# A change to a kernel

A Trainium2 kernel in Tile for eight cores. Each change is traced through the code before it is run; then its result is given, and at the end why.

## The inputs

From the reference program:

~~~python
D_MODEL = 1024
BATCH = 1
SEQ = 4096
DEPTH = 1
CHUNK = 64
N_LEFT_CHUNKS = 8
BAND = (N_LEFT_CHUNKS + 1) * CHUNK
MIX_WIDTH = D_MODEL
ATTN_WIDTH = MIX_WIDTH // 2
HEAD_DIM = 64
N_HEADS = ATTN_WIDTH // HEAD_DIM
REL_CLIP = 256
POOL_WIDTH = MIX_WIDTH - ATTN_WIDTH
POOL_WINDOWS = (2, 4, 8, 16)
N_POOL_GROUPS = len(POOL_WINDOWS)
POOL_GROUP = POOL_WIDTH // N_POOL_GROUPS
IN_WIDTH = 3 * ATTN_WIDTH + POOL_WIDTH + MIX_WIDTH
EPS = 1e-6
NEG_INF = -1e30
kernel_name = "hybrid_chunk_attn_pool_block"
_drawn_inputs = setup_float32
def setup_float32(seed: int = 0) -> dict:
    key = jax.random.key(0)
    ks = jax.random.split(key, 12)
    f32 = jnp.float32
    x = jax.random.normal(ks[0], (BATCH, SEQ, D_MODEL), f32)
    c = jax.random.normal(ks[1], (BATCH, D_MODEL), f32)
    norm_g = 1.0 + 0.02 * jax.random.normal(ks[2], (DEPTH, D_MODEL), f32)
    w_ada = 0.5 * D_MODEL ** -0.5 * jax.random.normal(ks[3], (DEPTH, D_MODEL, 3 * D_MODEL), f32)
    b_ada = 0.02 * jax.random.normal(ks[4], (DEPTH, 3 * D_MODEL), f32)
    w_in = D_MODEL ** -0.5 * jax.random.normal(ks[5], (DEPTH, D_MODEL, IN_WIDTH), f32)
    q_norm_g = 1.0 + 0.02 * jax.random.normal(ks[6], (DEPTH, HEAD_DIM), f32)
    k_norm_g = 1.0 + 0.02 * jax.random.normal(ks[7], (DEPTH, HEAD_DIM), f32)
    rel_bias = 0.5 * jax.random.normal(ks[8], (DEPTH, N_HEADS, 2 * REL_CLIP + 1), f32)
    w_pool = POOL_GROUP ** -0.5 * jax.random.normal(ks[9], (DEPTH, N_POOL_GROUPS, POOL_GROUP, POOL_GROUP), f32)
    pool_scale = 1.0 + 0.02 * jax.random.normal(ks[10], (DEPTH, POOL_WIDTH), f32)
    w_out = MIX_WIDTH ** -0.5 * jax.random.normal(ks[11], (DEPTH, MIX_WIDTH, D_MODEL), f32)
    return {"x": x, "c": c, "norm_g": norm_g, "w_ada": w_ada, "b_ada": b_ada,
            "w_in": w_in, "q_norm_g": q_norm_g, "k_norm_g": k_norm_g,
            "rel_bias": rel_bias, "w_pool": w_pool, "pool_scale": pool_scale,
            "w_out": w_out}
def setup_float32(seed=0):
    import zlib
    import numpy as np
    out = dict(_drawn_inputs(seed))
    spreads = {}
    factors = {'norm_g': 7.117,
     'b_ada': 3.612,
     'q_norm_g': 8.0,
     'k_norm_g': 8.0,
     'rel_bias': 6.399,
     'pool_scale': 8.0}
    for name, (base, spread) in spreads.items():
        noise = np.random.default_rng([zlib.crc32(name.encode()), seed]).standard_normal(out[name].shape)
        drawn = base * np.exp(spread * noise) if base else spread * noise
        out[name] = __import__('jax').numpy.asarray(drawn.astype(out[name].dtype))
    for name, factor in factors.items():
        out[name] = (out[name] * factor).astype(out[name].dtype)
    return out
def setup_inputs():
    return {k: jnp.asarray(v).astype(jnp.bfloat16) for k, v in setup_float32(0).items()}
~~~

## The kernel

This version passes the check below.

~~~python
import ml_dtypes
import numpy as np
import concourse.bass as bass
from concourse import mybir
from concourse.libnrt import (
    PhysicalAddress,
    get_dma_mask_from_physical,
    logical_to_physical_core_id,
)
from concourse.masks import make_identity
BF = mybir.dt.bfloat16
F32 = mybir.dt.float32
ACT = mybir.ActivationFunctionType
ALU = mybir.AluOpType
AX = mybir.AxisListType
POOL = mybir.EngineType.Pool
SP = mybir.EngineType.SP
N_ARMS = 512
WINDOWS = (2, 4, 8, 16)
EPS = 1e-6
MASKED = -1e30
def input_shard_spec():
    every = ("core_a", "core_b", "hbm")
    return {
        "x": (None, every, None),
        "w_ada": (None, None, every),
        "b_ada": (None, every),
    }
def _band_tables():
    s = np.arange(128)[:, None]
    t = np.arange(128)[None, :]
    t16 = np.arange(16)[None, :]
    body = np.zeros((128, 4, 128), np.float32)
    first = np.zeros((128, 4, 128), np.float32)
    prev = np.zeros((128, 4, 16), np.float32)
    for g, w in enumerate(WINDOWS):
        inside = (s <= t) & (s > t - w)
        body[:, g] = inside / w - (s == t)
        first[:, g] = inside / np.minimum(t + 1, w) - (s == t)
        prev[:, g] = ((s - 128) > (t16 - w)) / w
    flat = lambda a: a.reshape(128, -1)
    ordinary = np.concatenate([flat(body), flat(prev), np.zeros((128, 2))], axis=1)
    rank0 = np.concatenate(
        [flat(first), flat(prev) * 0, np.full((128, 2), MASKED)], axis=1
    )
    per_rank = np.stack([rank0] + [ordinary] * 7)
    return per_rank.astype(ml_dtypes.bfloat16), ordinary.astype(ml_dtypes.bfloat16)
def _targets(arm):
    rank = arm.logical % 8
    base = arm.logical - rank
    phys = [
        logical_to_physical_core_id(base + r, arm.node_id_4 & 1, trn_type="TRN2")
        for r in range(8)
    ]
    return rank, phys
def _engines(phys, src, dst):
    return get_dma_mask_from_physical(phys[src], phys[dst])
def kernel(tc, ins, outs):
    nc = tc.nc
    out = outs[0]
    x, w_in, w_out = ins["x"], ins["w_in"], ins["w_out"]
    per_rank_np, ordinary_np = _band_tables()
    per_rank_tab = nc.inline_tensor(per_rank_np, name="band_first")
    ordinary_tab = nc.inline_tensor(ordinary_np, name="band_rest")
    gate_dram = nc.dram_tensor("gate_row", [8, 128], F32)
    ext_dram = nc.dram_tensor("bias_ext", [8, 768], BF)
    recv = {i: nc.dram_tensor(f"recv{i}", [8, 128, 1024], BF) for i in (2, 3)}
    arm_phys = [logical_to_physical_core_id(r, 0, trn_type="TRN2") for r in range(8)]
    into0 = sum(bin(_engines(arm_phys, r, 0)).count("1") for r in range(1, 8))
    from contextlib import ExitStack
    with ExitStack() as es:
        cst = es.enter_context(tc.tile_pool(name="cst", bufs=1))
        big = es.enter_context(tc.tile_pool(name="big", bufs=1))
        wk = es.enter_context(tc.tile_pool(name="wk", bufs=2))
        sm = es.enter_context(tc.tile_pool(name="sm", bufs=4))
        att = es.enter_context(tc.tile_pool(name="att", bufs=3))
        ps = es.enter_context(tc.psum_pool(name="ps", bufs=1))
        def bank(b, shape=(128, 512), dt=F32):
            return ps.tile(list(shape), dt, name=f"bank{b}", offset=2048 * b)
        PV = 5
        fil_banks = [4, 6, 7]
        def filt(keep=False):
            b = fil_banks.pop(0)
            if not keep:
                fil_banks.append(b)
            return bank(b)
        ident = cst.tile([128, 128], BF, name="ident")
        ident_f = cst.tile([24, 24], F32, name="ident_f")
        flip = cst.tile([128, 128], BF, name="flip")
        warm = cst.tile([128, 512], BF, name="warm")
        c_rows = cst.tile([8, 128], BF, name="c_rows")
        g_rows = cst.tile([8, 128], BF, name="g_rows")
        stage = cst.tile([8, 128], BF, name="stage")
        cz = cst.tile([128, 8, 9], BF, name="cz")
        gcol = cst.tile([128, 8], F32, name="gcol")
        flag = cst.tile([128, 1], F32, name="flag")
        cols = cst.tile([128, 8], F32, name="cols")
        wada = cst.tile([128, 8, 384], BF, name="wada", tag="wg")
        bada = cst.tile([3, 128], BF, name="bada")
        modrow = cst.tile([3, 128], F32, name="modrow")
        every = cst.tile([24, 128], F32, name="every")
        eps_t = cst.tile([128, 1], F32, name="eps_t")
        modc = cst.tile([128, 16], F32, name="modc")
        G = cst.tile([128, 8], F32, name="G")
        qg = cst.tile([128, 1], F32, name="qg")
        bandF = cst.tile([128, 578], BF, name="bandF")
        bandR = cst.tile([128, 578], BF, name="bandR")
        ext = cst.tile([8, 768], BF, name="ext")
        rb = cst.tile([8, 513], BF, name="rb")
        wpool = cst.tile([128, 4, 128], BF, name="wpool")
        xt = big.tile([128, 4, 1024], BF, name="xt")
        hT = big.tile([128, 8, 512], BF, name="hT")
        win = big.tile([128, 8, 3072], BF, name="win")
        recv_sb = {i: big.tile([128, 7, 1024], BF, name=f"recv_sb{i}") for i in (0, 1)}
        wout = big.tile([128, 8, 1024], BF, name="wout")
        kvo = big.tile([128, 2, 4, 512], BF, name="kvo")
        kvh = big.tile([128, 2, 4, 512], BF, name="kvh")
        qz = big.tile([128, 4, 2, 512], BF, name="qz")
        szT = big.tile([128, 8, 512], BF, name="szT")
        u = big.tile([128, 4, 512], BF, name="u")
        uh = big.tile([128, 512], BF, name="uh")
        yT = big.tile([128, 8, 512], BF, name="yT")
        bias = big.tile([128, 8, 640], BF, name="bias")
        kTo, vo = kvo[:, 0], kvo[:, 1]
        kTh, vh = kvh[:, 0], kvh[:, 1]
        es.enter_context(tc.manual_schedule())
        nc.scalar.dma_start(out=c_rows[:], in_=ins["c"][0].rearrange("(a p) -> a p", p=128))
        nc.scalar.dma_start(out=bada[:], in_=ins["b_ada"][0].rearrange("(a p) -> a p", p=128))
        nc.scalar.dma_start(out=g_rows[:], in_=ins["norm_g"][0].rearrange("(a p) -> a p", p=128))
        nc.scalar.dma_start(out=rb[:], in_=ins["rel_bias"][0])
        for half in range(2):
            nc.sync.dma_start(out=wada[:, half * 4:half * 4 + 4, :], in_=ins["w_ada"][0, half * 512:half * 512 + 512].rearrange("(k p) c -> p k c", p=128))
        for i in range(4):
            nc.sync.dma_start(out=xt[:, i, :], in_=x[0, i * 128:(i + 1) * 128, :])
        def load_win(c0, k, n, w=512):
            nc.sync.dma_start(
                out=win[:, k:k + n, c0:c0 + w],
                in_=w_in[0, k * 128:(k + n) * 128, c0:c0 + w].rearrange("(k p) c -> p k c", p=128),
            )
        load_win(512, 0, 2)
        nc.vector.memset(warm[:], 0.0)
        nc.vector.memset(eps_t[:], EPS)
        nc.vector.memset(cz[:], 0.0)
        nc.vector.memset(uh[:], 0.0)
        warm_act = sm.tile([128, 1], F32, name="ss")
        nc.scalar.activation(out=warm_act[:], in_=eps_t[:], func=ACT.Sqrt)
        make_identity(nc, ident[:])
        nc.gpsimd.memset(ident_f[:], 0.0)
        make_identity(nc, ident_f[:], nomemset=True)
        shared = [every[:], kvh[:], uh[:]] + [recv[i][:, :, :] for i in (2, 3)] + [recv_sb[i][:] for i in (0, 1)]
        cc = es.enter_context(
            tc.collective(replica_groups=[list(range(8))], shared_outs=shared, sems=10)
        )
        s_mod, s_kv, s_u = cc.sems[0], cc.sems[1], cc.sems[2]
        s_out = cc.sems[3:10]
        nc.gpsimd.memset(flip[:], 0.0)
        nc.gpsimd.affine_select(out=flip[:], in_=flip[:], compare_op=ALU.not_equal, fill=1.0, base=-127, pattern=[[1, 128]], channel_multiplier=1)
        nc.gpsimd.memset(qz[64:128, :, 0, :], 0.0)
        nc.gpsimd.memset(qz[0:64, :, 1, :], 0.0)
        def spin(n):
            w = bank(7)
            for _ in range(n):
                nc.tensor.matmul(w[:], lhsT=warm[:, 0:128], rhs=warm[:], start=True, stop=True)
        spin(6)
        pc = bank(4, (128, 1024), BF)
        nc.tensor.transpose(pc[:, 0:8], c_rows[:], ident[0:8, 0:8])
        for j in range(3):
            nc.vector.tensor_copy(out=cz[:, :, 4 * j], in_=pc[:, 0:8])
        spin(2)
        pm = bank(5)
        for k in range(8):
            for j in range(3):
                nc.tensor.matmul(pm[0:3, 0:128], lhsT=cz[:, k, 3 * j:3 * j + 3], rhs=wada[:, k, j * 128:(j + 1) * 128], start=k == 0 and j == 0, stop=k == 7 and j == 2)
        def rms_stats(i, eng):
            ss = sm.tile([128, 1], F32, name="ss2")
            junk = wk.tile([128, 1024], BF, name="junk", tag="jk")
            if eng == "act":
                nc.scalar.activation(out=junk[:], in_=xt[:, i, :], func=ACT.Square, accum_out=ss[:])
            else:
                nc.vector.tensor_tensor_reduce(out=junk[:], in0=xt[:, i, :], in1=xt[:, i, :], scale=1.0, scalar=0.0, op0=ALU.mult, op1=ALU.add, accum_out=ss[:])
            return ss
        def rms_root(ss):
            sd = sm.tile([128, 1], F32, name="sd")
            nc.scalar.activation(out=sd[:], in_=ss[:], func=ACT.Sqrt, scale=1.0 / 1024, bias=eps_t[:])
            return sd
        def rms_apply(i, sd):
            rs = sm.tile([128, 1], F32, name="rs")
            nc.vector.reciprocal(out=rs[:], in_=sd[:])
            xi = wk.tile([128, 1024], BF, name="xn", tag="xo", bufs=3)
            nc.vector.tensor_scalar(out=xi[:], in0=xt[:, i, :], scalar1=rs[:], scalar2=None, op0=ALU.mult)
            return xi
        xT = [bank(b, (128, 2, 512), BF) for b in range(4)]
        def rms_turn(i, xi):
            for k in range(8):
                nc.tensor.transpose(xT[k // 2][:, k % 2, i * 128:(i + 1) * 128], xi[:, k * 128:(k + 1) * 128], ident[:])
        sd0 = rms_root(rms_stats(0, "act"))
        nc.vector.tensor_tensor(out=modrow[:], in0=pm[0:3, 0:128], in1=bada[:], op=ALU.add)
        nc.vector.memset(win[0:1, 2, 512:513], 0.0)
        inc = cc.remote_dma_broadcast_einops(every[:], modrow[:], remote_sem=s_mod, repeat="R p f -> S (R p) f")
        load_win(512, 2, 2)
        load_win(512, 4, 2)
        load_win(512, 6, 2)
        pg = bank(4, (128, 1024), BF)
        nc.tensor.transpose(pg[:, 0:8], g_rows[:], ident[0:8, 0:8])
        ss1 = rms_stats(1, "dve")
        ss2 = rms_stats(2, "act")
        sd1 = rms_root(ss1)
        sd2 = rms_root(ss2)
        spin(2)
        rms_turn(0, rms_apply(0, sd0))
        rms_turn(1, rms_apply(1, sd1))
        nc.vector.tensor_copy(out=gcol[:], in_=pg[:, 0:8])
        sd3 = rms_root(rms_stats(3, "act"))
        rms_turn(2, rms_apply(2, sd2))
        xi = rms_apply(3, sd3)
        cc.wait_inc(s_mod, inc, acquire=[every[:]])
        pmc = bank(5)
        nc.tensor.transpose(pmc[:, 0:24], every[:], ident_f[:])
        nc.vector.scalar_tensor_tensor(out=G[:], in0=pmc[:, 8:16], scalar=1.0, in1=gcol[:], op0=ALU.add, op1=ALU.mult)
        nc.vector.tensor_copy(out=modc[:], in_=pmc[:, 0:16])
        rms_turn(3, xi)
        for k in range(8):
            src = xT[k // 2][:, k % 2, :]
            if k in (2, 3, 6, 7):
                nc.scalar.activation(out=hT[:, k, :], in_=src, func=ACT.Identity, scale=G[:, k:k + 1], bias=modc[:, k:k + 1])
            else:
                nc.vector.tensor_scalar(out=hT[:, k, :], in0=src, scalar1=G[:, k:k + 1], scalar2=modc[:, k:k + 1], op0=ALU.mult, op1=ALU.add)
        nc.sync.dma_start(out=gate_dram[:, :], in_=every[16:24, :])
        for k in range(0, 8, 4):
            load_win(1024, k, 4)
        nc.sync.dma_start(out=stage[0:4, :], in_=ins["pool_scale"][0].rearrange("(a p) -> a p", p=128))
        for row, name in ((4, "q_norm_g"), (5, "k_norm_g")):
            for half in range(2):
                nc.sync.dma_start(out=stage[row:row + 1, half * 64:(half + 1) * 64], in_=ins[name][:, :])
        nc.gpsimd.tensor_copy(out=ext[:, 0:383], in_=rb[:, 0:1].to_broadcast([8, 383]))
        nc.gpsimd.tensor_copy(out=ext[:, 383:767], in_=rb[:, 0:384])
        nc.gpsimd.memset(ext[:, 767:768], 0.0)
        nc.sync.dma_start(out=ext_dram[:, :], in_=ext[:])
        for k in range(0, 8, 4):
            load_win(0, k, 4)
        pid = nc.sync.partition_id()
        nc.sync.dma_start(out=bandF[:], in_=per_rank_tab[bass.ds(pid, 1), :, :].rearrange("a p c -> (a p) c"))
        nc.sync.dma_start(out=bias[:], in_=bass.AP(ext_dram, 0, [[1, 128], [768, 8], [1, 640]]))
        for k in range(0, 8, 4):
            load_win(1536, k, 4)
        gate_b = cst.tile([128, 1536], F32, name="gate_b", tag="wg")[:, 0:1024]
        nc.sync.dma_start(out=gate_b[:], in_=bass.AP(gate_dram, 0, [[0, 128], [1, 1024]]))
        for k in range(0, 8, 4):
            load_win(2048, k, 4)
        def rows_to_cols(tp, n, reverse, ms=range(4)):
            if not reverse:
                for m in ms:
                    nc.tensor.transpose(tp[:, m * 128:(m + 1) * 128], n[:, m * 128:(m + 1) * 128], ident[:])
                return tp
            for m in ms:
                nc.tensor.matmul(tp[:, m * 128:(m + 1) * 128], lhsT=n[:, m * 128:(m + 1) * 128], rhs=flip[:], start=True, stop=True)
            return tp
        def proj_rows(ps, i, c0, ks=range(8)):
            for k in ks:
                nc.tensor.matmul(ps, lhsT=hT[:, k, i * 128:(i + 1) * 128], rhs=win[:, k, c0:c0 + 512], start=k == 0, stop=k == 7)
        def norm_square(ps):
            sq = wk.tile([128, 512], F32, name="sq", tag="jk")
            nc.scalar.activation(out=sq[:], in_=ps, func=ACT.Square)
            return sq
        def norm_stats(sq):
            ss = sm.tile([128, 8], F32, name="hss")
            nc.vector.tensor_reduce(out=ss[:], in_=sq[:].rearrange("p (h d) -> p h d", d=64), axis=AX.X, op=ALU.add)
            sd = sm.tile([128, 8], F32, name="hsd")
            nc.scalar.activation(out=sd[:], in_=ss[:], func=ACT.Sqrt, scale=1.0 / 64, bias=eps_t[:])
            return sd
        def norm_apply(ps, sd):
            rs = sm.tile([128, 8], F32, name="hrs")
            nc.vector.reciprocal(out=rs[:], in_=sd[:])
            n = wk.tile([128, 512], BF, name="hn")
            nc.vector.tensor_tensor(
                out=n[:].rearrange("p (h d) -> p h d", d=64),
                in0=ps.rearrange("p (h d) -> p h d", d=64),
                in1=rs[:].unsqueeze(2).to_broadcast([128, 8, 64]),
                op=ALU.mult,
            )
            return n
        kp = [bank(4 + i) for i in range(4)]
        for k in range(8):
            for i in range(4):
                nc.tensor.matmul(kp[i][:], lhsT=hT[:, k, i * 128:(i + 1) * 128], rhs=win[:, k, 512:1024], start=k == 0, stop=k == 7)
        def k_out(i, n):
            tp = rows_to_cols(bank(4 + i, (128, 1024), BF), n, False)
            nc.vector.tensor_copy(out=kTo[:, :, i * 128:(i + 1) * 128], in_=tp[:, 0:512].rearrange("p (m t) -> p m t", m=4))
        def do_v(i):
            vp = bank(i)
            proj_rows(vp[:], i, 1024)
            nc.scalar.copy(out=vo[:, i, :], in_=vp[:])
        sd0 = norm_stats(norm_square(kp[0][:]))
        sq1 = norm_square(kp[1][:])
        do_sq2 = lambda: norm_square(kp[2][:])
        sd1 = norm_stats(sq1)
        n0 = norm_apply(kp[0][:], sd0)
        sd2 = norm_stats(do_sq2())
        n1 = norm_apply(kp[1][:], sd1)
        sd3 = norm_stats(norm_square(kp[3][:]))
        do_v(0)
        do_v(1)
        n2 = norm_apply(kp[2][:], sd2)
        k_out(0, n0)
        n3 = norm_apply(kp[3][:], sd3)
        do_v(2)
        k_out(1, n1)
        do_v(3)
        k_out(2, n2)
        k_out(3, n3)
        nc.vector.memset(wout[0:1, 0, 0:1], 0.0)
        def send_next(srcs, dst, sem):
            for arm in tc.SwitchCoreId([POOL], n=N_ARMS):
                rank, phys = _targets(arm)
                to, frm = (rank + 1) % 8, (rank - 1) % 8
                pa = PhysicalAddress.from_phys(phys[to])
                cc.remote_dma_fused([bass.RemoteDMATransfer(
                    dma_engine_mask=_engines(phys, rank, to), srcs=[srcs],
                    dsts=[bass.Dst(dst, rid=arm.pa.rid, pnc=pa.pnc, write_sem=sem.sem)])])
                cc.wait_inc(sem, bin(_engines(phys, frm, rank)).count("1"), acquire=[dst])
        nc.gpsimd.tensor_copy(out=flag[:], in_=bandF[:, 576:577])
        nc.gpsimd.memset(bias[64:128, :, 576:640], MASKED)
        nc.gpsimd.memset(bias[0:64, :, 0:64], MASKED)
        nc.gpsimd.tensor_scalar(out=bias[:, :, 0:128], in0=bias[:, :, 0:128], scalar1=flag[:], scalar2=None, op0=ALU.add)
        nc.gpsimd.tensor_scalar(out=gate_b[:], in0=gate_b[:], scalar1=0.5, scalar2=None, op0=ALU.mult)
        send_next(kvo[:], kvh[:], s_kv)
        nc.sync.dma_start(out=wout[:], in_=w_out[0].rearrange("(k p) c -> p k c", p=128))
        for k in range(0, 8, 4):
            load_win(2560, k, 4)
        nc.sync.dma_start(out=bandR[:], in_=ordinary_tab[:, :])
        nc.sync.dma_start(out=wpool[:], in_=ins["w_pool"][0].rearrange("g i o -> i g o"))
        pcol = bank(3, (128, 1024), BF)
        nc.tensor.transpose(pcol[:, 0:6], stage[0:6, :], ident[0:6, 0:6])
        nc.vector.tensor_copy(out=cols[:, 0:6], in_=pcol[:, 0:6])
        nc.vector.scalar_tensor_tensor(out=qg[:], in0=cols[:, 4:5], scalar=0.125, in1=cols[:, 5:6], op0=ALU.mult, op1=ALU.mult)
        def q_out(i, n):
            tp = rows_to_cols(bank(7 - i), n, True)
            for hh in range(2):
                ps64 = slice(hh * 64, (hh + 1) * 64)
                dst = qz[ps64, :, hh, i * 128:(i + 1) * 128]
                src = tp[ps64, 0:512].rearrange("p (m t) -> p m t", m=4)
                if hh == 0:
                    nc.vector.tensor_scalar(out=dst, in0=src, scalar1=qg[ps64, :], scalar2=None, op0=ALU.mult)
                else:
                    nc.scalar.activation(out=dst, in_=src, func=ACT.Copy, scale=qg[ps64, :])
        qp = {i: bank(7 - i) for i in (3, 2, 1, 0)}
        qs = lambda i: norm_stats(norm_square(qp[i][:]))
        proj_rows(qp[3][:], 3, 0)
        sd3 = qs(3)
        proj_rows(qp[2][:], 2, 0)
        n3 = norm_apply(qp[3][:], sd3)
        sd2 = qs(2)
        q_out(3, n3)
        proj_rows(qp[1][:], 1, 0)
        n2 = norm_apply(qp[2][:], sd2)
        sd1 = qs(1)
        q_out(2, n2)
        proj_rows(qp[0][:], 0, 0)
        n1 = norm_apply(qp[1][:], sd1)
        sd0 = qs(0)
        order = [(i, h) for i in (3, 2, 1, 0) for h in range(8)]
        negm, rsum, pvs, pts, ps_ = {}, {}, {}, {}, {}
        def scores(n):
            i, h = order[n]
            m, hh = divmod(h, 2)
            sps = bank(2 * (n % 2), (128, 1024))
            tok = slice(i * 128, (i + 1) * 128)
            if h == 0:
                negm[i] = sm.tile([128, 8], F32, name="negm")
                rsum[i] = sm.tile([128, 8], F32, name="rsum")
            nh = (4 - i) * 128
            nc.tensor.matmul(sps[:, 512 - nh:512], lhsT=qz[:, m, hh, tok], rhs=kTh[:, m, i * 128:512], start=True, stop=True)
            nc.tensor.matmul(sps[:, 512:512 + (i + 1) * 128], lhsT=qz[:, m, hh, tok], rhs=kTo[:, m, 0:(i + 1) * 128], start=True, stop=True)
            sp = att.tile([128, 640], F32, name="sp", bufs=2)
            nc.vector.tensor_tensor_reduce(
                out=sp[:], in0=sps[:, i * 128:i * 128 + 640], in1=bias[:, h, :], scale=-1.0, scalar=3.0e38,
                op0=ALU.add, op1=ALU.min, accum_out=negm[i][:, h:h + 1])
            if i > 0:
                t = 4 - i
                blk = bias[:, h, t * 128:(t + 1) * 128]
                nc.gpsimd.tensor_scalar(out=blk, in0=blk, scalar1=flag[:], scalar2=None, op0=ALU.add)
            p = att.tile([128, 640], BF, name="p")
            nc.scalar.activation(out=p[:], in_=sp[:], func=ACT.Exp, scale=-1.0, bias=negm[i][:, h:h + 1], accum_out=rsum[i][:, h:h + 1])
            ps_[n] = p
        def turn(n):
            p = ps_.pop(n)
            tp = bank(2 * (n % 2), (128, 1024), BF)
            for t in range(5):
                nc.tensor.transpose(tp[:, t * 128:(t + 1) * 128], p[:, t * 128:(t + 1) * 128], ident[:])
            pt = att.tile([128, 640], BF, name="pt", bufs=2)
            nc.vector.tensor_copy(out=pt[:], in_=tp[:, 0:640])
            pts[n] = pt
        def values(n):
            i, h = order[n]
            if h == 0:
                pvs[i] = bank(PV)
            pt = pts.pop(n)
            for t in range(5):
                w = i + t
                v = vh[:, w, h * 64:(h + 1) * 64] if w < 4 else vo[:, w - 4, h * 64:(h + 1) * 64]
                nc.tensor.matmul(pvs[i][:, h * 64:(h + 1) * 64], lhsT=pt[:, t * 128:(t + 1) * 128], rhs=v, start=t == 0, stop=t == 4)
        a_tiles = {}
        def normalise(i, h0, h1):
            if h0 == 0:
                a_tiles[i] = wk.tile([128, 512], BF, name="a")
            rinv = sm.tile([128, 8], F32, name="rinv")
            nc.vector.reciprocal(out=rinv[:, h0:h1], in_=rsum[i][:, h0:h1])
            nc.vector.tensor_tensor(
                out=a_tiles[i][:, h0 * 64:h1 * 64].rearrange("p (h d) -> p h d", d=64),
                in0=pvs[i][:, h0 * 64:h1 * 64].rearrange("p (h d) -> p h d", d=64),
                in1=rinv[:, h0:h1].unsqueeze(2).to_broadcast([128, h1 - h0, 64]), op=ALU.mult)
        def gated(i, m0, m1):
            tok = slice(i * 128, (i + 1) * 128)
            tp = rows_to_cols(filt(), a_tiles[i], True, range(m0, m1))
            nc.vector.tensor_tensor(
                out=yT[:, m0:m1, tok], in0=tp[:, m0 * 128:m1 * 128].rearrange("p (m t) -> p m t", t=128),
                in1=szT[:, m0:m1, tok], op=ALU.mult)
        later = []
        def flush():
            while later:
                later.pop(0)()
        def fill_u(i):
            ps_u = filt()
            for k in range(0, 8, 2):
                proj_rows(ps_u[:], i, 1536, range(k, k + 2))
                if k == 6:
                    nc.scalar.copy(out=u[:, i, :], in_=ps_u[:])
                yield 2
        def fill_z(g):
            zp = filt()
            c0 = 2048 + g * 128
            for k in range(8):
                nc.tensor.matmul(zp[:], lhsT=win[:, k, c0:c0 + 128], rhs=hT[:, k, :], start=k == 0, stop=k == 7)
                if k == 7:
                    t = wk.tile([128, 512], F32, name="t", tag="jk")
                    nc.scalar.activation(out=t[:], in_=zp[:], func=ACT.Tanh, scale=0.5)
                    later.append(lambda: nc.vector.scalar_tensor_tensor(out=szT[:, g, :], in0=t[:], scalar=1.0, in1=zp[:], op0=ALU.add, op1=ALU.mult))
                if k % 2:
                    yield 2
        mixes = {}
        def fill_mix(g):
            mp = filt()
            ch = slice(g * 128, (g + 1) * 128)
            for i in (3, 2, 1, 0):
                band = bandF if i == 0 else bandR
                before = uh[:, ch] if i == 0 else u[:, i - 1, ch]
                nc.tensor.matmul(mp[:, i * 128:(i + 1) * 128], lhsT=u[:, i, ch], rhs=band[:, g * 128:(g + 1) * 128], start=True, stop=False)
                nc.tensor.matmul(mp[:, i * 128:i * 128 + 16], lhsT=before, rhs=band[:, 512 + g * 16:512 + (g + 1) * 16], start=False, stop=True)
            mixes[g] = wk.tile([128, 512], BF, name="mix")
            nc.scalar.copy(out=mixes[g][:], in_=mp[:])
            yield 1.2
        def fill_pool(g):
            flush()
            yp = filt()
            nc.tensor.matmul(yp[:], lhsT=wpool[:, g, :], rhs=mixes[g][:], start=True, stop=True)
            nc.vector.scalar_tensor_tensor(out=yT[:, 4 + g, :], in0=yp[:], scalar=cols[:, g:g + 1], in1=szT[:, 4 + g, :], op0=ALU.mult, op1=ALU.mult)
            yield 1
        def deliver(i, o, cs, sem):
            tok = slice(i * 128, (i + 1) * 128)
            for arm in tc.SwitchCoreId([POOL, SP], n=N_ARMS):
                rank, phys = _targets(arm)
                if rank == 0:
                    nc.gpsimd.dma_start(out=out[0, tok, cs], in_=o[:, cs])
                    landed = recv[i][1:8, :, cs] if i in recv else recv_sb[i][:, :, cs]
                    cc.wait_inc(sem, into0, acquire=[landed])
                    dst = out[0].rearrange("(r j p) d -> j r p d", r=8, j=4)[i, 1:8, :, cs]
                    if i not in recv:
                        dst = dst.rearrange("r p d -> p r d")
                    nc.sync.dma_start(out=dst, in_=landed)
                else:
                    pa = PhysicalAddress.from_phys(phys[0])
                    there = recv[i][rank][:, cs] if i in recv else recv_sb[i][:, rank - 1, cs]
                    cc.remote_dma(there, o[:, cs], remote_sem=sem, pid=pa.pnc, routing_id=arm.pa.rid, dma_engine_mask=_engines(phys, rank, 0))
        def out_mm(po, i, half, ms, first, last):
            tok = slice(i * 128, (i + 1) * 128)
            for m in ms:
                nc.tensor.matmul(po[:], lhsT=yT[:, m, tok], rhs=wout[:, m, half * 512:(half + 1) * 512], start=first and m == ms[0], stop=last and m == ms[-1])
        def fill_out(i):
            o = wk.tile([128, 1024], BF, name="o", tag="xo", bufs=3)
            for half in range(2):
                cs = slice(half * 512, (half + 1) * 512)
                po = filt()
                out_mm(po, i, half, (4, 5), True, False)
                yield 2
                out_mm(po, i, half, (6, 7), False, False)
                yield 2
                out_mm(po, i, half, (0, 1), False, False)
                yield 2
                out_mm(po, i, half, (2, 3), False, True)
                def fin(po=po, cs=cs, half=half):
                    nc.vector.tensor_tensor(out=o[:, cs], in0=po[:], in1=xt[:, i, cs], op=ALU.add)
                    if half == 1:
                        deliver(i, o, slice(0, 1024), s_out[i])
                later.append(fin)
                yield 2
        last_po = []
        def fill_last():
            for half in range(2):
                last_po.append(filt(keep=True))
                out_mm(last_po[half], 0, half, (4, 5, 6, 7), True, False)
                yield 4
        def chain(*gens):
            for g in gens:
                yield from g
        pace = {3: 5.0, 2: 5.0, 1: 5.0, 0: 3.2}
        fillers = chain(
            fill_u(1), fill_u(0), *[fill_z(g) for g in range(5)], fill_mix(0),
            fill_z(5), fill_pool(0), fill_mix(1), fill_z(6), fill_pool(1), fill_mix(2),
            fill_z(7), fill_pool(2), fill_mix(3), fill_pool(3), fill_out(3), fill_out(2), fill_out(1), fill_last())
        scores(0)
        scores(1)
        u3 = bank(4)
        proj_rows(u3[:], 3, 1536)
        nc.scalar.copy(out=u[:, 3, :], in_=u3[:])
        send_next(u[112:128, 3, :], uh[112:128, :], s_u)
        q_out(1, n1)
        n0 = norm_apply(qp[0][:], sd0)
        for _ in fill_u(2):
            pass
        q_out(0, n0)
        wout_jobs = [(m, half) for m in range(8) for half in range(2)]
        spent, budget = 0.0, 0.0
        for n, (i, h) in enumerate(order):
            turn(n)
            if n > 0:
                values(n - 1)
            if n > 0 and h == 0:
                normalise(i + 1, 0, 8)
            flush()
            if h == (4 if i == 2 else 1) and i < 3:
                gated(i + 1, 0, 4)
            if n < 16:
                m, half = wout_jobs[n]
                w = wout[:, m, half * 512:(half + 1) * 512]
                nc.gpsimd.tensor_tensor(out=w, in0=w, in1=gate_b[:, half * 512:(half + 1) * 512], op=ALU.mult)
            if i == 0 and h == 5:
                normalise(0, 0, 4)
            if i == 0 and h == 6:
                gated(0, 0, 2)
            budget += pace[i]
            placed = n + 2 >= 32
            while spent < budget:
                if not placed and spent >= budget - pace[i] + 3.9:
                    scores(n + 2)
                    placed = True
                spent += next(fillers, 99)
            if not placed:
                scores(n + 2)
        for _ in fillers:
            pass
        flush()
        values(31)
        for half in range(2):
            out_mm(last_po[half], 0, half, (0, 1), False, False)
        normalise(0, 4, 8)
        gated(0, 2, 4)
        o = wk.tile([128, 1024], BF, name="o", tag="xo", bufs=3)
        for half in range(2):
            out_mm(last_po[half], 0, half, (2, 3), False, True)
            for b in range(2):
                cs = slice(half * 512 + b * 256, half * 512 + (b + 1) * 256)
                nc.vector.tensor_tensor(out=o[:, cs], in0=last_po[half][:, b * 256:(b + 1) * 256], in1=xt[:, 0, cs], op=ALU.add)
                deliver(0, o, cs, s_out[(0, 4, 5, 6)[2 * half + b]])
~~~

## The check

Each version is built for the chip and then run in the instruction-level simulator with its race detector on. The run must end, and the outputs must be finite and agree with the reference within bounds. A version can fail by a data race, a semaphore race, a deadlock, NaN or inf, wrong values, a read of memory that it has not written, or a refusal by the build. The simulator fills memory that was never written with NaN and refuses most reads of bytes that still belong to an earlier tile. Tile gives a tile its slot at its first write; tiles of one tag take their slots in the order in which the code first writes them, while other ready work may be reordered; a deadlock over slots is found when the kernel is built.

## Change 1, to the kernel above

~~~diff
--- before.py
+++ after.py
@@ -79,8 +79,9 @@
             return ps.tile(list(shape), dt, name=f"bank{b}", offset=2048 * b)
         PV = 5
         fil_banks = [4, 6, 7]
-        def filt(keep=False):
-            b = fil_banks.pop(0)
+        def filt(only=(4, 6, 7), keep=False):
+            b = next(b for b in fil_banks if b in only)
+            fil_banks.remove(b)
             if not keep:
                 fil_banks.append(b)
             return bank(b)
@@ -350,12 +351,14 @@
         proj_rows(qp[2][:], 2, 0)
         n3 = norm_apply(qp[3][:], sd3)
         sd2 = qs(2)
+        proj_rows(qp[1][:], 1, 0, range(4))
         q_out(3, n3)
-        proj_rows(qp[1][:], 1, 0)
+        proj_rows(qp[1][:], 1, 0, range(4, 8))
         n2 = norm_apply(qp[2][:], sd2)
         sd1 = qs(1)
+        proj_rows(qp[0][:], 0, 0, range(4))
         q_out(2, n2)
-        proj_rows(qp[0][:], 0, 0)
+        proj_rows(qp[0][:], 0, 0, range(4, 8))
         n1 = norm_apply(qp[1][:], sd1)
         sd0 = qs(0)
         order = [(i, h) for i in (3, 2, 1, 0) for h in range(8)]
@@ -426,8 +429,8 @@
                 if k == 6:
                     nc.scalar.copy(out=u[:, i, :], in_=ps_u[:])
                 yield 2
-        def fill_z(g):
-            zp = filt()
+        def fill_z(g, only=(4, 6, 7)):
+            zp = filt(only)
             c0 = 2048 + g * 128
             for k in range(8):
                 nc.tensor.matmul(zp[:], lhsT=win[:, k, c0:c0 + 128], rhs=hT[:, k, :], start=k == 0, stop=k == 7)
@@ -439,7 +442,7 @@
                     yield 2
         mixes = {}
         def fill_mix(g):
-            mp = filt()
+            mp = filt((4,))
             ch = slice(g * 128, (g + 1) * 128)
             for i in (3, 2, 1, 0):
                 band = bandF if i == 0 else bandR
@@ -451,7 +454,7 @@
             yield 1.2
         def fill_pool(g):
             flush()
-            yp = filt()
+            yp = filt((4,))
             nc.tensor.matmul(yp[:], lhsT=wpool[:, g, :], rhs=mixes[g][:], start=True, stop=True)
             nc.vector.scalar_tensor_tensor(out=yT[:, 4 + g, :], in0=yp[:], scalar=cols[:, g:g + 1], in1=szT[:, 4 + g, :], op0=ALU.mult, op1=ALU.mult)
             yield 1
@@ -477,22 +480,20 @@
                 nc.tensor.matmul(po[:], lhsT=yT[:, m, tok], rhs=wout[:, m, half * 512:(half + 1) * 512], start=first and m == ms[0], stop=last and m == ms[-1])
         def fill_out(i):
             o = wk.tile([128, 1024], BF, name="o", tag="xo", bufs=3)
-            for half in range(2):
-                cs = slice(half * 512, (half + 1) * 512)
-                po = filt()
-                out_mm(po, i, half, (4, 5), True, False)
-                yield 2
-                out_mm(po, i, half, (6, 7), False, False)
-                yield 2
-                out_mm(po, i, half, (0, 1), False, False)
-                yield 2
-                out_mm(po, i, half, (2, 3), False, True)
-                def fin(po=po, cs=cs, half=half):
-                    nc.vector.tensor_tensor(out=o[:, cs], in0=po[:], in1=xt[:, i, cs], op=ALU.add)
-                    if half == 1:
-                        deliver(i, o, slice(0, 1024), s_out[i])
-                later.append(fin)
-                yield 2
+            po = [filt(), filt()]
+            for ms in ((4, 5), (6, 7), (0, 1), (2, 3)):
+                if ms == (0, 1):
+                    flush()
+                for half in range(2):
+                    cs = slice(half * 512, (half + 1) * 512)
+                    out_mm(po[half], i, half, ms, ms[0] == 4, ms[0] == 2)
+                    if ms[0] == 2:
+                        t = wk.tile([128, 512], F32, name="t", tag="jk")
+                        nc.scalar.copy(out=t[:], in_=po[half][:])
+                        nc.gpsimd.tensor_tensor(out=o[:, cs], in0=t[:], in1=xt[:, i, cs], op=ALU.add)
+                        if half == 1:
+                            deliver(i, o, slice(0, 1024), s_out[i])
+                    yield 2
         last_po = []
         def fill_last():
             for half in range(2):
@@ -502,21 +503,31 @@
         def chain(*gens):
             for g in gens:
                 yield from g
+        def weave(big, *small):
+            for n, cost in enumerate(big):
+                yield cost
+                if n % 2 == 0 and n // 2 < len(small):
+                    yield from small[n // 2]
         pace = {3: 5.0, 2: 5.0, 1: 5.0, 0: 3.2}
+        zb = (6, 7)
         fillers = chain(
-            fill_u(1), fill_u(0), *[fill_z(g) for g in range(5)], fill_mix(0),
-            fill_z(5), fill_pool(0), fill_mix(1), fill_z(6), fill_pool(1), fill_mix(2),
-            fill_z(7), fill_pool(2), fill_mix(3), fill_pool(3), fill_out(3), fill_out(2), fill_out(1), fill_last())
+            fill_u(1), fill_u(0), *[fill_z(g) for g in range(4)],
+            weave(fill_z(4, zb), fill_mix(0)),
+            weave(fill_z(5, zb), fill_pool(0), fill_mix(1)),
+            weave(fill_z(6, zb), fill_pool(1), fill_mix(2)),
+            weave(fill_z(7, zb), fill_pool(2), fill_mix(3)),
+            fill_pool(3), fill_out(3), fill_out(2), fill_out(1), fill_last())
         scores(0)
         scores(1)
         u3 = bank(4)
         proj_rows(u3[:], 3, 1536)
-        nc.scalar.copy(out=u[:, 3, :], in_=u3[:])
+        nc.vector.tensor_copy(out=u[:, 3, :], in_=u3[:])
         send_next(u[112:128, 3, :], uh[112:128, :], s_u)
         q_out(1, n1)
         n0 = norm_apply(qp[0][:], sd0)
-        for _ in fill_u(2):
-            pass
+        u2 = bank(5)
+        proj_rows(u2[:], 2, 1536)
+        nc.scalar.copy(out=u[:, 2, :], in_=u2[:])
         q_out(0, n0)
         wout_jobs = [(m, half) for m in range(8) for half in range(2)]
         spent, budget = 0.0, 0.0
~~~

### Trace

1. Hunks in order.
 - `filt(only, keep)`: takes the first bank of `fil_banks` that is in `only`, then appends it again.
 - Q projections: `proj_rows(qp[1])` and `proj_rows(qp[0])` are split in two around `q_out(3)` and `q_out(2)` (banks 4 to 7).
 - `fill_z`: gains `only`.
 - `fill_mix`, `fill_pool`: fixed to bank 4.
 - `fill_out`: two banks at once, evacuated by ScalarE into `t` (tag `jk`, 2 slots), then added on GpSimd; the deferred `fin` goes.
 - `weave`: puts pool and mix steps inside `fill_z(4..7, zb)`, `zb = (6, 7)`.
 - `u3` is copied by VectorE; `u2` uses `bank(5)` instead of `fill_u(2)`.

2. Q split. `qp[1]` is bank 6, and `q_out(3, n3)` writes bank 4 between its halves. `start=k == 0, stop=k == 7` still brackets one group, and a first matmul clears only its own bank's bits. `q_out(2)` in bank 5 between the halves of `qp[0]` (bank 7) is alike. Each `n` is made before its `q_out` reuses the bank, so this closes.

3. `u2 = bank(5)`. Bank 5 last held `q_out(2)`'s tile, read in that call, ahead of `u2`. The next user is `pvs[3] = bank(PV)` in `values(0)`, after `nc.scalar.copy(out=u[:, 2, :], in_=u2[:])`. The bytes are free at both ends.

4. Operands of the new `fill_out`. ScalarE reads PSUM and writes fp32 to SBUF; `nc.gpsimd.tensor_tensor` reads `t` and `xt`, both SBUF, and writes `o`, SBUF. The Trainium skill's PSUM page bars GpSimd from PSUM, and none is touched here. The `jk` slots are the same size (512 fp32 against 1024 bf16), and each new `t` is read at once by the next line.

5. Filler trips before the weave. `fill_u(2)` no longer rotates, so `fil_banks` begins `[4, 6, 7]`. u1 takes 4, u0 6, z0 7, z1 4, z2 6, z3 7, which leaves `[4, 6, 7]`. z4 with `zb` takes 6, leaving `[4, 7, 6]`; mix0 takes 4, leaving `[7, 6, 4]`; z5 takes 7, leaving `[6, 4, 7]`; pool0 takes 4, leaving `[6, 7, 4]`.

6. Timing against the loop: `budget += pace[i]` gives 5(n+1) up to n=23. u1, u0 and z0 to z3 end at cost 48. At n=9 spent reaches 50 (z4's first yield). At n=10: 51.2 (mix0), 53.2, 55.2. At n=11: 57.2 (z4's k=7, its read appended to `later`), 59.2 (z5's k=0,1 in bank 7), 60.2 (pool0, whose `flush()` runs z4's read). z4's read of bank 6 is therefore emitted before anyone takes 6 again.

7. `gated` also rotates the list: does it break the alternation of 6 and 7? `if h == (4 if i == 2 else 1) and i < 3` gives n=12 for `gated(3, 0, 4)`. Its `filt()` finds `[6, 7, 4]` and takes 6, leaving `[7, 4, 6]`. z5 is only half done, in bank 7. Still at n=12: spent 62.2, 64.2, then mix1 takes 4 for 65.4, leaving `[7, 6, 4]`.

8. n=13, budget 70. The loop's `flush()` comes before the fillers and finds nothing from z5. The next step runs z5's k=6,7, emits its Tanh, and appends the lambda with `in1=zp[:]`, bank 7; spent is 67.4. As 67.4 < 70, the following `next` opens z6: `next(b for b in fil_banks if b in only)` on `[7, 6, 4]` returns 7. z6's matmuls k=0,1 are written into a new tile on bank 7 before z5's read of its `zp` has been emitted. Spent is 69.4.

9. Can a `flush()` fall between? The candidates are the loop's, at the head of an iteration, and `fill_pool`'s. pool1 follows z6's first yield, not precedes it: `weave` yields `cost` before `yield from small[n // 2]`. No flush intervenes; z5's read of bank 7 is traced behind z6's first writes.

10. What lies between on the queues? At 69.4 the test `spent >= budget - pace[i] + 3.9` is 69.4 >= 68.9, so `scores(15)` is emitted here: PE matmuls into bank 2, then VectorE's `tensor_tensor_reduce` reading them. Only then does pool1's `flush()` (69.4 < 70) emit `scalar_tensor_tensor(... in1=zp[:] ...)` on VectorE.

11. Waits. A tile's release depends on all its accessors, and the new bank 7 tile gets the bytes once the old one is released. So z6's first matmul waits for VectorE's read of z5's `zp`. VectorE is strict FIFO by the skill's TensorE page, so that read stands behind the reduce of `scores(15)`. The reduce waits for `scores(15)`'s matmuls, which stand behind z6's matmul on PE, and matmuls run in program order. `manual_schedule` is in force, so the traced order is presumably kept. The cycle is PE → VectorE → PE. Without a wait on the release, the read would instead meet bytes of the later tile, which the check also refuses.

12. Could the rotation recover on another core or schedule? The list and costs are Python values, equal in every build. The fault is certain.

13. Remaining places. Jobs on `wout` end at n=15, and `fill_out(3)` starts at cost 88.8, n=17, after them and after `gated(3)`. `gated(2)` is at n=17 and `fill_out(2)` reaches ms (0,1) at about n=22. `gated(1)` is at n=25, taking the third bank inside `fill_out(1)`, whose (0,1) comes at n=26. These orders hold.

14. Weighing: one fault, certain in the traced order, at n=13 on bank 7. The first effect expected is a cyclic wait for the PSUM tile's release, found when the kernel is built. A refused read of another tile's bytes is the less likely form, and wrong values less likely still. The forecast is a deadlock.

Verdict before the run: it deadlocks (chance of passing: 4 in 100).

### Result

The version deadlocked.

~~~text
concourse.bass_interp.DeadlockException: Deadlock detected!
Tile bank7_3119 (needed by I-3120, InstMatmult from kernel.py::436) is waiting for a slot of tag 'offset=14336 bytes=2048 bufs=1 align_bytes=32' of pool 'ps' (bufs=1); all of that tag's slots are held by bank7_3043.
If the tiles on a line above must be live at the same time, raise bufs= for their tag or give some of them another tag.
If tiles on the same bytes must be live at the same time, give one of them other bytes, for example with offset= or a larger ring window.
Core 0, ins I-3121, InstMatmult from kernel.py::436 deadlocked waiting for instruction I-3120, InstMatmult from kernel.py::436 to start in instruction I-3121
Core 0, ins I-3123, InstMatmult from kernel.py::375 deadlocked waiting for instruction I-3121, InstMatmult from kernel.py::436 to start in instruction I-3123
Core 0, ins I-3124, InstMatmult from kernel.py::376 deadlocked waiting for instruction I-3123, InstMatmult from kernel.py::375 to start in instruction I-3124
Core 0, ins I-3126, InstCustomDveAnt from kernel.py::378 deadlocked waiting for instruction I-3123, InstMatmult from kernel.py::375 to complete in instruction I-3126
Core 0, ins I-3126, InstCustomDveAnt from kernel.py::378 deadlocked waiting for instruction I-3124, InstMatmult from kernel.py::376 to complete in instruction I-3126
Core 0, ins I-3127, InstTensorScalarPtr from kernel.py::384 deadlocked waiting for instruction I-3126, InstCustomDveAnt from kernel.py::378 to complete in instruction I-3127
Core 0, ins I-3129, InstActivation from kernel.py::386 deadlocked waiting for instruction I-3126, InstCustomDveAnt from kernel.py::378 to complete in instruction I-3129
Core 0, ins I-3130, InstTensorScalarPtr from kernel.py::440 deadlocked waiting for instruction I-3126, InstCustomDveAnt from kernel.py::378 to start in instruction I-3130
[cut]
~~~

## Trying a fix

Steps 8 to 11 found this fault. bank7_3119 is z6's tile and bank7_3043 is z5's, whose read still sits in `later`; I-3123, I-3124 and I-3126 are `scores(15)`, and I-3130 is likely pool1's matmul. Step 7's `gated` turned the list, so banks must be pinned.

~~~diff
--- before.py
+++ after.py
@@ -510,11 +510,10 @@
                     yield from small[n // 2]
         pace = {3: 5.0, 2: 5.0, 1: 5.0, 0: 3.2}
-        zb = (6, 7)
         fillers = chain(
             fill_u(1), fill_u(0), *[fill_z(g) for g in range(4)],
-            weave(fill_z(4, zb), fill_mix(0)),
-            weave(fill_z(5, zb), fill_pool(0), fill_mix(1)),
-            weave(fill_z(6, zb), fill_pool(1), fill_mix(2)),
-            weave(fill_z(7, zb), fill_pool(2), fill_mix(3)),
+            weave(fill_z(4, (6,)), fill_mix(0)),
+            weave(fill_z(5, (7,)), fill_pool(0), fill_mix(1)),
+            weave(fill_z(6, (6,)), fill_pool(1), fill_mix(2)),
+            weave(fill_z(7, (7,)), fill_pool(2), fill_mix(3)),
             fill_pool(3), fill_out(3), fill_out(2), fill_out(1), fill_last())
         scores(0)
~~~

z6 now takes bank 6, whose z4 and `gated(3)` reads are already emitted; z7 takes 7 after pool1's `flush()` emits z5's read. At n=17 the list is [6, 7, 4], so `gated(2)` takes 6 beside unfinished z7. `fill_out` then takes 7 and 6, 4 and 7, 6 and 4; `gated(1)` gets 7, and the last pair is 6 and 7. No unfinished bank is reused. A fault hidden behind the deadlock remains the main risk, though a pass is likely. Chance of passing: 86 in 100.

The patched version passed the check.

The pass confirms that the four pins cure the fault; the patched version was not run on a chip. By the rotation worked by hand, only z6's pin changes the outcome: z4 and z5 took 6 and 7 before the patch, and once z6 has 6, `(6, 7)` would give z7 bank 7 as well. No pin was tested alone. The try's "banks must be pinned" is too strong: by the same reading, a `flush()` after z5 and before z6's `filt()` would also issue z5's read in time. Given up is the free choice between 6 and 7. The weave stays.

One reading in the try is false: "I-3130 is likely pool1's matmul". The message calls it `InstTensorScalarPtr` at line 440, z5's deferred `scalar_tensor_tensor` on VectorE.

## Why change 1 failed

The deciding rule comes from the message: bank 7 has one slot (`bufs=1`), and a new tile gets it only once the earlier tile releases it. The earlier tile's deferred last read must therefore not stand behind work that waits for the new tile's write. Issuing the read before the bank is taken again ensures this. Here it was issued after `scores(15)`, whose reduce I-3126 waits for matmuls queued behind z6's blocked one.

Before the change, `fill_pool(0)` ran `flush()` directly after `fill_z(5)`, so z5's read was issued before `fill_z(6)` took any bank.

On a chip. The build stops while the instructions are being ordered, so no program exists and nothing reaches a chip.

The trace in hindsight. Steps 7 to 11 decided it: the rotation, the missing flush and the cycle hold.

Two side details are false. Step 7, "z5 is only half done": when `gated(3)` runs, spent is 60.2 and z5 has issued k=0,1, two of eight matmuls. Step 10, "PE matmuls into bank 2": `bank(2 * (n % 2), (128, 1024))` in F32 is 4096 bytes, so the second matmul, from column 512, lands in bank 3. Neither touches the cycle.

Step 11 guessed that the traced order is "presumably kept"; the chain of waits bears that out. Its alternative, a refused read, did not occur. No second fault was named, and the patched version showed none.

To carry over. When a PSUM bank's last read is deferred to a list, and the bank rotation is narrowed or shared with an out-of-turn taker, run the rotation by hand and check that the read is issued before the same bank is taken again, or at least ahead of any work on the reader's engine that waits, directly or through another engine's queue, for the new tile's first write.
